# A change to a kernel

A Trainium2 kernel in Tile. Each change is traced through the code before it is run; then its result is given, and at the end why.

## The inputs

From the reference program:

~~~python
D_MODEL = 1024
BATCH = 1
SEQ = 512
DEPTH = 2
HEAD_DIM = 64
GMLP_WIDTH = D_MODEL // 4
GMLP_GROUPS = GMLP_WIDTH // HEAD_DIM
GMLP_CHUNK = 128
DSA_WIDTH = 3 * D_MODEL // 8
DSA_HEADS = DSA_WIDTH // HEAD_DIM
DSA_PATTERNS = ((128, 1), (512, 4), (2048, 16))
DSA_BLOCK = 64
GDN_WIDTH = D_MODEL - GMLP_WIDTH - DSA_WIDTH
GDN_HEADS = GDN_WIDTH // HEAD_DIM
GDN_CONV = 5
GDN_CHUNK = 64
ROT_DIM = HEAD_DIM // 4
ROPE_THETA = 500000.0
N_EXPERTS = 16
D_EXPERT = D_MODEL
EC_CAPACITY = 2
PLE_DIM = 256
NORM_EPS = 1e-6
MASK_VALUE = -1e30
IN_SPLITS = (GMLP_WIDTH, GMLP_WIDTH, DSA_WIDTH, DSA_WIDTH, DSA_WIDTH,
             3 * GDN_WIDTH, GDN_WIDTH, 2 * GDN_HEADS, 2 * GDN_HEADS)
IN_WIDTH = sum(IN_SPLITS)
MIX_WIDTH = GMLP_WIDTH + DSA_WIDTH + GDN_WIDTH
kernel_name = 'hybrid_bidir_encoder_block'
F32 = jnp.float32
~~~

The reference program's inputs, by name, type and shape:

~~~text
x: float32 [1, 512, 1024]
p: float32 [2, 1, 512, 256]
positions: int32 [1, 512]
g_mix: float32 [2, 1024]
w_in: float32 [2, 1024, 3224]
ln_v_g: float32 [2, 4, 64]
ln_v_b: float32 [2, 4, 64]
w_s: float32 [2, 4, 128, 128]
b_s: float32 [2, 4, 128]
q_norm_g: float32 [2, 64]
k_norm_g: float32 [2, 64]
conv_w: float32 [2, 5, 1152]
a_log: float32 [2, 2, 6]
dt_bias: float32 [2, 2, 6]
o_norm_g: float32 [2, 64]
w_out: float32 [2, 1024, 1024]
g_ffn: float32 [2, 1024]
w_router: float32 [2, 1024, 16]
w_e_gate: float32 [2, 16, 1024, 1024]
w_e_up: float32 [2, 16, 1024, 1024]
w_e_down: float32 [2, 16, 1024, 1024]
w_ple: float32 [2, 256, 1024]
g_ple: float32 [2, 1024]
g_ple_gate: float32 [2, 1024]
w_ple_gate: float32 [2, 1024, 1024]
~~~

## The kernel

This version passes the check below. Parts that the changes do not touch are left out, as marked.

~~~python
import math
from collections import deque
from contextlib import ExitStack
from itertools import chain
import numpy as np
import concourse.bass as bass
import concourse.tile as tile
from concourse import mybir
F32 = mybir.dt.float32
F32R = mybir.dt.float32r
I32 = mybir.dt.int32
AF = mybir.ActivationFunctionType
ALU = mybir.AluOpType
AX = mybir.AxisListType
PSUM = bass.MemoryType.PSUM
DRAM = bass.MemoryType.DRAM
D = 1024
S = 512
DEPTH = 2
NT = S // 128
KD = D // 128
# ... lines 22 to 24 left out
NE = 16
CAP = 64
C = 32
NCH = S // C
# ... lines 29 to 40 stand in the diff
    loc = r % C
    b = np.arange(C)
    parts = {}
    parts["ident"] = np.eye(128)
    parts["iota"] = np.broadcast_to(np.arange(1, CAP + 1)[None, :], (128, CAP))
    parts["mgt"] = same & (r[:, None] > r[None, :])
    parts["mlt"] = same & (r[:, None] < r[None, :])
# ... lines 48 to 65 stand in the diff
    parts["upto"] = r[:, None] <= r[None, :]
    parts["ones"] = np.ones((128, 128))
    off, cols = {}, []
# ... lines 69 to 74 left out
    d = np.abs(r[:, None] - (np.arange(S + 384)[None, :] - 384))
    cnt = (d <= 64).astype(np.int64) + ((d % 4 == 0) & (d <= 256)) + (d % 16 == 0)
    am = np.where(cnt > 0, np.log(np.maximum(cnt, 1)), -1e30).astype(np.float32)
    return np.ascontiguousarray(np.concatenate(cols, 1)), off, am
# ... lines 79 to 89 stand in the diff
    def __init__(self, ctx, tc, A, out, dbg=None, layers=DEPTH, stop=None):
        self.ctx, self.tc, self.nc, self.A, self.out = ctx, tc, tc.nc, A, out
        self.dbg = dbg or {}
# ... lines 93 to 95 left out
        self.cp = ctx.enter_context(tc.tile_pool(name="const", bufs=1))
        self.ps = ctx.enter_context(tc.tile_pool(name="ps", bufs=1, space=PSUM))
    def mark(self, label):
        pass
# ... lines 100 to 102 left out
    def pb(self, shape, name, dtype=F32):
        return self.ps.tile(shape, dtype, tag="b", name=name, bufs=2)
    def pc(self, shape, name, dtype=F32):
        return self.ps.tile(shape, dtype, tag="c", name=name, bufs=2)
    def pg(self, shape, name, dtype=F32):
        return self.ps.tile(shape, dtype, tag="g", name=name, bufs=4)
    def slot(self, name):
        return self.cp.tile([128, 2048], F32, tag="slot", name=name, bufs=SLOTS)
    def gslot(self, name):
        return self.cp.tile([128, 2048], F32, tag="gslot", name=name, bufs=2)
# ... lines 113 to 120 left out
    def small(self, shape, name, bufs=1):
        return self.sm.tile(shape, F32, tag="s_" + name, name=name, bufs=bufs)
    def cst(self, name):
        o, n = COFF[name]
        return self.const[:, o:o + n] if o < CKEEP else self.mconst[:, o - CKEEP:o - CKEEP + n]
    def ppar(self, l, name):
        o, n = PP[name]
        return self.pp[:, l, o:o + n]
# ... lines 129 to 135 left out
        v.tensor_scalar(x, ss, scale, eps, op0=ALU.mult, op1=ALU.add)
# ... lines 137 to 139 left out
        for _ in range(3):
# ... lines 141 to 148 left out
        v.tensor_scalar(x, ss, scale, eps, op0=ALU.mult, op1=ALU.add)
# ... lines 150 to 152 left out
        for _ in range(3):
# ... lines 154 to 156 left out
        nc, cp, A = self.nc, self.cp, self.A
        self.const = cp.tile([128, CKEEP], F32, name="cst")
        self.ident = self.cst("ident")
# ... lines 160 to 166 left out
    def setup2(self, l):
        nc, A = self.nc, self.A
        if l == 0:
            nc.scalar.dma_start(self.pp, A["pp"])
# ... lines 171 to 176 stand in the diff
        for t in tiles:
            self.nc.sync.dma_start(self.x(t), self.xsrc[:, t, :])
    def x(self, t):
        return self.xt[t // 2][:, t % 2, :]
    def trig(self):
        nc = self.nc
        v = nc.vector
        pi = self.cp.tile([128, NT], I32, name="pos_i")
# ... lines 185 to 196 left out
        c2 = float(np.float32(np.floor((two_pi - c1) * 2 ** 21) / 2 ** 21))
# ... lines 198 to 214 left out
    def split(self, hi, lo, src, scale=1.0):
        self.nc.scalar.activation(rr_(hi), src, AF.Copy, scale=scale)
# ... lines 217 to 221 left out
        ts = slice(t * 128, (t + 1) * 128)
        for half in range(2):
# ... lines 224 to 228 left out
    def wtile(self, src, cols, nk=KD):
        tv = self.slot("w")[:, :nk * cols].rearrange("p (k n) -> p k n", k=nk)
        self.nc.sync.dma_start(tv, src.rearrange("(k p) n -> p k n", p=128))
        return tv
    def wplan(self, specs):
        self.wq, self.wraw = list(specs), []
        self.wload()
    def wload(self, small=False):
        if self.wq:
            src, cols, nk = self.wq.pop(0)
            if small:
                kp = nk // 4
                raw = [self.t(1 + i % 2, [128, kp, cols], "wraw") for i in range(4)]
                for i in range(4):
                    self.nc.sync.dma_start(raw[i], src[i * kp * 128:(i + 1) * kp * 128, :]
                                           .rearrange("(k p) n -> p k n", p=128))
                self.wraw.append((raw, cols, nk))
            else:
                self.wraw.append(([self.wtile(src, cols, nk)], cols, nk))
    def wnext(self, ahead=True, small=False, gain=None, pieces=1, dve=0):
        raw, cols, nk = self.wraw.pop(0)
        n = nk * cols
        if n <= 1024:
            both = self.slot("whl")
            hi, lo = (both[:, i * 1024:i * 1024 + n] for i in range(2))
        else:
            hi, lo = self.slot("whi")[:, :n], self.slot("wlo")[:, :n]
        hi, lo = (a.rearrange("p (k n) -> p k n", k=nk) for a in (hi, lo))
        kp = nk // len(raw)
        for i, w in enumerate(raw):
            ks = slice(i * kp, (i + 1) * kp)
            step = max(kp // pieces, 1)
            for j, k in enumerate(range(0, kp, step)):
                ks = slice(i * kp + k, i * kp + k + step)
                wk = w[:, k:k + step]
                if gain is not None:
                    self.nc.gpsimd.tensor_tensor(wk, wk, gain[:, ks, None].to_broadcast([128, step, cols]), op=ALU.mult)
                self.nc.scalar.activation(rr_(hi[:, ks, :]), wk, AF.Copy)
                e = self.nc.vector if dve and j % dve == dve - 1 else self.nc.gpsimd
                e.tensor_tensor(rr_(lo[:, ks, :]), wk, hi[:, ks, :], op=ALU.subtract)
        if ahead:
            self.wload(small)
        return rr_(hi), rr_(lo)
    def mm3(self, p, lh, ll, rh, rl, first, last):
        pe = self.nc.tensor
        pe.matmul(p, lh, rh, start=first, stop=False)
        pe.matmul(p, lh, rl, start=False, stop=False)
        pe.matmul(p, ll, rh, start=False, stop=last)
    def proj_tok(self, w, t, name):
        cols = sum(hi.shape[2] for hi, _ in w)
# ... lines 279 to 285 left out
    def proj_cols(self, p, w, t, ks, k0=0):
        ts = slice(t * 128, (t + 1) * 128)
        for k in ks:
            self.mm3(p, rr_(self.xh[k // 4][:, k % 4, ts]), rr_(self.xl[k // 4][:, k % 4, ts]),
                     w[0][:, k - k0, :], w[1][:, k - k0, :], k == 0, k == KD - 1)
    def mixer(self, l):
        nc, tc, A = self.nc, self.tc, self.A
        with tc.tile_pool(name=f"mix{l}", bufs=1, reuse_waits="tile") as mp:
# ... lines 294 to 298 left out
            for tag, n, bufs in (("qk", 1024, 2), ("amask", S + 384, 1), ("wsT", 512, 1), ("mcst", CROUTE - CKEEP, 1),
                                 ("p1", 512, 3), ("p2", 512, 2)):
                for _ in range(bufs):
                    mp.tile([128, n], F32, tag=tag, name="place", bufs=bufs)
# ... lines 303 to 305 left out
            win, wo = A["w_in"][l], A["w_out"][l]
            specs = [(win[:, c:c + n], n, KD) for c, n in
                     [(C_AU, 256), (C_AU + 256, 256)]]
            specs += [(win[512 * i:512 * i + 512, C_GATE:C_GATE + 408], 408, 4) for i in range(2)]
            specs += [(win[:, c:c + n], n, KD) for c, n in
# ... lines 311 to 318 stand in the diff
                self.load_x(range(1, NT))
            xs = self.gslot("xs").rearrange("p (t d) -> p t d", t=2)
            tv = lambda name: self.slot(name).rearrange("p (k n) -> p k n", k=4)
            self.xh, self.xl = [tv("xh") for _ in range(2)], [tv("xl") for _ in range(2)]
# ... lines 323 to 336 left out
            self.gmlp_out(l)
            if l == 0:
                self.trig()
            nc.scalar.dma_start(self.amask, A["amask"])
# ... lines 341 to 353 stand in the diff
            nonlocal last
            with ExitStack() as st:
                if last is not None:
                    st.enter_context(self.tc.issue_after(last))
                r = next(gen, None)
            ins = self.nc.cur_bb.bb.instructions
            k = len(ins) - 1
            while ins[k] is not last and ins[k].engine != self.nc.tensor.engine:
                k -= 1
            last = ins[k]
            return r
# ... lines 365 to 372 stand in the diff
                return
            owed += r
            while owed > OWED:
                r = piece(fill)
# ... lines 377 to 379 left out
    def attn_qk(self, l, wq):
        self.mark("attn_qk")
        nc, mp = self.nc, self.mp
        v, act, pe, pool_e = nc.vector, nc.scalar, nc.tensor, nc.gpsimd
        at = [self.slot("att") for _ in range(3)]
        qT = self.qT = [a[:, 0:2 * S].rearrange("p (e n) -> p e n", e=2) for a in at]
# ... lines 386 to 398 left out
        gT = self.small([128, 2], "gT")
        pool_e.tensor_scalar(gT[:, 0:1], self.ppar(l, "qk_g")[:, 0:1], 0.125, None, op0=ALU.mult)
        pool_e.tensor_copy(gT[:, 1:2], self.ppar(l, "qk_g")[:, 1:2])
# ... lines 402 to 442 left out
        self.wload(small=True)
# ... lines 444 to 448 left out
        nc, A = self.nc, self.A
        v, act, pe, pool_e = nc.vector, nc.scalar, nc.tensor, nc.gpsimd
# ... lines 451 to 485 left out
        self.yTa = [ya_[:, 0], ya_[:, 1]]
# ... lines 487 to 500 left out
    def attn_v(self, l, wv):
        self.mark("attn_v")
        for t in range(NT):
            p = self.pb([128, 384], "vp")
            for i in range(2):
                self.mark("attn_v")
                for k in (4 * i, 4 * i + 2):
                    self.proj_cols(p, wv[i], t, range(k, k + 2), 4 * i)
                    yield 1.0
                self.qk_rest()
            for j in range(3):
                self.nc.scalar.activation(self.vat[j][:, t, :], p[:, 128 * j:128 * j + 128], AF.Copy)
    def core(self, l):
# ... lines 514 to 516 left out
        self.yTb = yb
        PTs = {}
        def first(j, t, hp):
# ... lines 520 to 561 left out
    def gate_decay(self, l):
        self.mark("gate")
        nc, A, mp = self.nc, self.A, self.mp
        v, act, pe, pool_e = nc.vector, nc.scalar, nc.tensor, nc.gpsimd
# ... lines 566 to 605 left out
        self.tap("beta", beta)
        gs = self.small([128, 2, NT, 6], "gs")
# ... lines 608 to 638 stand in the diff
        v, act, pe, pool_e = nc.vector, nc.scalar, nc.tensor, nc.gpsimd
        KQT = self.KQT = self.one([128, 3, NCH, 64], "KQT")
# ... lines 641 to 647 stand in the diff
            wts = ahead or self.wnext()
            for b in blocks:
                self.mark("qkv")
                part, j = divmod(b, 3)
                o = 128 * (b - blocks[0])
                wh, wl = (a[:, :, o:o + 128] for a in wts)
# ... lines 654 to 657 left out
                raw = self.t(1, [128, S + 4], "raw")
# ... lines 659 to 701 left out
    def qk_norms(self, pss, ktok):
        self.mark("qkv")
        v, pool_e = self.nc.vector, self.nc.gpsimd
        rk = self.rk = self.small([128, NT, 12], "rk")
        nk = self.nk = self.small([128, NT, 6], "nk")
        f = lambda a: a.rearrange("p t g -> p (t g)")
        ssx = self.rsqrt(f(rk), f(pss), 48, 1.0, 4 * EPS)
        v.tensor_tensor(nk, ssx.rearrange("p (t g) -> p t g", t=NT)[:, :, 0:6], rk[:, :, 0:6], op=ALU.mult)
        br = self.br = self.small([128, 2, 32], "br")
        v.memset(br[:, :, 24:32], 0.0)
        for dr in range(2):
# ... lines 713 to 724 stand in the diff
        KQT, g, rk = self.KQT, self.g, self.rk
        AT = self.AT = self.gslot("AT").rearrange("p (d m b) -> p d m b", d=2, m=32)
        pool_e.memset(AT[:, :, 24:32, :], 0.0)
# ... lines 728 to 733 stand in the diff
            for dr in range(2):
                pool_e.tensor_tensor(GC[:, dr], g[:, t, 6 * dr:6 * dr + 6, None].to_broadcast([128, 6, 32]),
                                cm[:, dr, None, :].to_broadcast([128, 6, 32]), op=ALU.mult)
            pD = self.pg([128, 2, 6, 32], "pD")
# ... lines 738 to 745 left out
            for hp in range(2):
                pG = self.pg([128, 3, 2, 32], "pG")
                lanes = slice(64 * hp, 64 * hp + 64)
                for j in range(3):
                    for c in range(4):
# ... lines 751 to 755 left out
                        pe.matmul(pG[32 * c:32 * c + 32, j], KQT[lanes, j, n, ko:ko + 32], rhs, start=True, stop=True)
                for dr in range(2):
                    Eh = E[:, dr].rearrange("p (j two) b -> p j two b", two=2)[:, :, hp, :]
# ... lines 759 to 764 stand in the diff
        v, act, pe, pool_e = nc.vector, nc.scalar, nc.tensor, nc.gpsimd
        br, AT = self.br, self.AT
        brT = self.small([128, 2, 32], "brT")
# ... lines 768 to 770 left out
        for dr in range(2):
# ... lines 772 to 782 left out
    def gdn_inv_T(self, l):
        self.mark("invT")
        v, pe, br, X = self.nc.vector, self.nc.tensor, self.br, self.X
        XT = self.XT = self.gslot("XT").rearrange("p (d m b) -> p d m b", d=2, m=32)
        for dr in range(2):
            Xd = X[:, dr] if dr == 0 else X[:, dr].rearrange("p i j -> p j i")
            v.transpose(XT[:, dr].rearrange("p m t -> p t m"), Xd)
        v.tensor_tensor(XT[:, :, 0:24], XT[:, :, 0:24], br[:, :, 0:24, None].to_broadcast([128, 2, 24, 32]), op=ALU.mult)
# ... lines 791 to 868 stand in the diff
        nc, mp = self.nc, self.mp
        v, act, pe = nc.vector, nc.scalar, nc.tensor
        o_sum = self.o_sum
        so = self.small([128, NT, 6], "so")
        ro_ = self.small([128, NT, 6], "ro_")
        self.yTc = [self.slot("yTc")[:, :3 * S].rearrange("p (j n) -> p j n", j=3) for _ in range(2)]
# ... lines 875 to 884 left out
        for t in range(NT):
            ot = o_sum[:, t, :].rearrange("p (h d) -> p h d", h=6)
            v.tensor_tensor(ot, ot, ro_[:, t, :, None].to_broadcast([128, 6, 64]), op=ALU.mult)
            v.tensor_tensor(o_sum[:, t, :], o_sum[:, t, :], self.gate[:, t, :], op=ALU.mult)
            pt = self.pc([128, 3, 128], "ycp")
            for j in range(3):
# ... lines 891 to 934 stand in the diff
        hl = ep.tile([128, NT, D], F32, tag="hl", name="hl")
        identr = ep.tile([128, 128], F32R, name="identr")
# ... lines 937 to 943 stand in the diff
        rs = ep.tile([128, NT], F32, name="rs")
        mc = ep.tile([128, 256], F32, tag="OT", name="mc", bufs=3)
        nc.scalar.dma_start(mc, A["cst"][:, CROUTE:])
# ... lines 947 to 993 left out
        v.tensor_reduce(thr, rev, axis=AX.X, op=ALU.min)
# ... lines 995 to 1000 left out
        above = ep.tile([128, 3, NE], F32, name="above")
# ... lines 1002 to 1004 left out
        pe.matmul(pr, upto, rr_(ge), start=True, stop=False)
# ... lines 1006 to 1011 left out
        slots = ep.tile([128, 2, NT, NE], F32, tag="OT", name="slots", bufs=3)
        v.tensor_tensor(slots, ge, pr, op=ALU.mult)
# ... lines 1014 to 1044 left out
        self.xe, self.OT, self.gsl = {}, {}, {}
        def gather(qd):
# ... lines 1047 to 1052 left out
            xe = self.gslot("xe").rearrange("p (k n) -> p k n", k=KD)
            for pi in (0, 1):
                self.xe[2 * qd + pi] = xe[:, :, 128 * pi:128 * pi + 128]
            for kp in range(4):
# ... lines 1057 to 1067 stand in the diff
                v.tensor_copy(rr_(affr[:, :, :, 0]), aff)
                v.tensor_tensor(rr_(affr[:, :, :, 1]), aff, affr[:, :, :, 0], op=ALU.subtract)
                v.tensor_copy(rr_(rsr[:, :, 0]), rs)
                v.tensor_tensor(rr_(rsr[:, :, 1]), rs, rsr[:, :, 0], op=ALU.subtract)
            for pi in (2 * qd, 2 * qd + 1):
                s0 = 128 * (pi % 2)
# ... lines 1074 to 1087 left out
                v.tensor_reduce(gsl[0:64, 0:1], pgs[0:64, 0:2], axis=AX.X, op=ALU.add)
                v.tensor_reduce(gsl[64:128, 0:1], pgs[64:128, 2:4], axis=AX.X, op=ALU.add)
                v.tensor_reduce(gsl[:, 3:4], pgs[:, 4:6], axis=AX.X, op=ALU.add)
# ... lines 1091 to 1097 stand in the diff
                ring.remove("slot")
# ... lines 1099 to 1118 stand in the diff
                self.mark("experts")
                wt = [etile(ws[ei][q * 256:(q + 1) * 256, :]) for ei in range(2)]
                for k in range(2):
                    kk = q * 2 + k
# ... lines 1123 to 1149 left out
        for pi in range(NE // 2):
# ... lines 1151 to 1167 left out
            sg = ep.tile([128, 1024], F32, tag="sg", name="sg", bufs=1)
# ... lines 1169 to 1174 left out
            hid = ep.tile([128, 1024], F32, tag="hid", name="hid", bufs=1)
            hidT = ep.tile([128, KD, 128], F32, tag="hidT", name="hidT", bufs=2)
# ... lines 1177 to 1183 left out
            if pi == 5:
                for part in (hh, hl):
                    for t in range(NT):
                        pool_e.tensor_tensor(self.x(t), self.x(t), part[:, t, :], op=ALU.add)
            self.mark("experts")
            for nh in range(2):
# ... lines 1190 to 1196 stand in the diff
            pY = [self.pg([128, 512], "pY") for _ in range(2)]
            run(gemm([A["w_e_down"][l, i] for i in es_], hidT, pY))
            yh = ep.tile([128, 1024], F32, tag="yh", name="yh", bufs=1)
            yl = ep.tile([128, 1024], F32, tag="yl", name="yl", bufs=1)
# ... lines 1201 to 1216 left out
        yh = ep.tile([128, 1024], F32, tag="yh", name="yh", bufs=1)
        yl = ep.tile([128, 1024], F32, tag="yl", name="yl", bufs=1)
        for c in range(4):
            self.mark("experts")
            cs = slice(256 * c, 256 * c + 256)
            pY = self.pg([128, 256], "pY")
            for half in range(2):
                rows = slice(512 * half, 512 * half + 512)
# ... lines 1225 to 1231 stand in the diff
                        pe.matmul(pY[64 * ei:64 * ei + 64, :], hidT[:, 4 * half + k, 64 * ei:64 * ei + 64],
                                  wt[ei][:, k, :], start=(half + k == 0), stop=(half * k == 3))
            act.activation(rr_(yh[:, cs]), pY, AF.Copy, scale=gsl[:, 0:1])
            v.scalar_tensor_tensor(rr_(yl[:, cs]), pY, gsl[:, 0:1], yh[:, cs], op0=ALU.mult, op1=ALU.subtract)
            self.mark("scatter")
            for t in range(NT):
# ... lines 1238 to 1240 left out
                xv = self.x(t)[:, cs]
                v.tensor_tensor(xv, p, xv, op=ALU.add)
                junk = ep.tile([128, 256], F32, tag="hid", name="junk", bufs=1)
# ... lines 1244 to 1256 left out
        v.tensor_reduce(ssum, sq2, axis=AX.X, op=ALU.add)
# ... lines 1258 to 1298 left out
def layout(inp):
    f = {k: np.asarray(a) for k, a in inp.items()}
    L = DEPTH
    pp = np.concatenate([
        f["conv_w"].reshape(L, 5, 9, 128).transpose(3, 0, 2, 1).reshape(128, L, 45),
# ... lines 1304 to 1310 stand in the diff
    arrays = {
        "x": f["x"], "positions": f["positions"],
        "pT": f["p"][:, 0].transpose(0, 2, 1),
# ... lines 1314 to 1319 left out
    }
    return {k: np.ascontiguousarray(a) for k, a in arrays.items()}
def kernel(**inputs):
# ... lines 1323 to 1329 stand in the diff
    with tile.TileContext(nc, schedule_with_timeline_sim=True) as tc, ExitStack() as ctx:
        K(ctx, tc, A, out).run()
    r = run_bass_kernel_spmd(nc, [{f"in_{k}_dram": a for k, a in arrays.items()}], core_ids=[0])
    return r.results[0]["out_0_dram"]
~~~

## The check

Each version is built for the chip and then run in the instruction-level simulator with its race detector on. The run must end, and the outputs must be finite and agree with the reference within bounds. A version can fail by a data race, a semaphore race, a deadlock, NaN or inf, wrong values, a read of memory that it has not written, or a refusal by the build. The simulator fills memory that was never written with NaN and refuses most reads of bytes that still belong to an earlier tile. Tile gives a tile its slot at its first write; tiles of one tag take their slots in the order in which the code first writes them, while other ready work may be reordered; a deadlock over slots is found when the kernel is built.

## Change 1, to the kernel above

~~~diff
--- before.py
+++ after.py
@@ -29,12 +29,11 @@
 EPS = 1e-6
 THETA = 500000.0
 C_AU, C_BQ, C_CQ, C_GATE, C_A = 0, 512, 1664, 2816, 3200
-SLOTS = 12
+SLOTS = 11
+WX = 5
 OWED = 0.5
-INIT = 3
-FILLS = (1.9, 1.5, 1.1)
+FILLS = (1.0, 1.0, 1.0)
 QKV_BLOCKS = ((4, 5), (2, 3), (0, 1), (6, 7), (8,))
-WO_COLS = ((0, 384), (384, 384), (768, 256))
 def shape_constants():
     r = np.arange(128)
     same = (r[:, None] // C) == (r[None, :] // C)
@@ -48,18 +47,13 @@
     parts["cmask"] = np.stack([loc[:, None] <= b[None, :], loc[:, None] >= b[None, :]], 1)
     parts["negm"] = np.stack([np.where(b[None, :] >= loc[:, None], 0.0, -30000.0),
                               np.where(b[None, :] <= loc[:, None], 0.0, -30000.0)], 1)
-    lane = np.arange(64)
-    eg = np.zeros((128, 2, 2, 2, 64))
+    parts["mle"] = same & (r[:, None] <= r[None, :])
+    parts["mge"] = same & (r[:, None] >= r[None, :])
     ci = np.zeros((128, 4, 64))
-    for half in range(2):
-        for par in range(2):
-            inc = (r // C) == (2 * half + par)
-            eg[:, half, 0, par] = inc[:, None] & (loc[:, None] <= lane[None, :] % C)
-            eg[:, half, 1, par] = inc[:, None] & (loc[:, None] >= lane[None, :] % C)
     for c in range(4):
         ci[:, c] = ((r // C) == c)[:, None]
-    parts["egm"] = eg
     parts["cim"] = ci
+    parts["eye2"] = np.tile(np.eye(64), (2, 1))
     parts["bones"] = np.stack([r < 64, r >= 64], 1)
     parts["invf"] = np.broadcast_to(
         (np.float32(THETA) ** (-np.arange(8, dtype=np.float32) * np.float32(2.0) / np.float32(16)))[None, :], (128, 8))
@@ -79,11 +73,14 @@
 CONST, COFF, AMASK = shape_constants()
 CROUTE = CONST.shape[1] - 256
 CKEEP = 128 + CAP
-PP = {"conv": (0, 45), "b_s": (45, 4), "qk_g": (49, 2), "g_ffn": (51, 8), "g_pg": (59, 8)}
-PPW = 67
+PP = {"conv": (0, 45), "b_s": (45, 4), "qk_g": (49, 2), "g_ffn": (51, 8), "g_pg": (59, 8), "g_exp": (67, 8)}
+PPW = 75
 PR = {"ln_g": (0, 256), "ln_b": (256, 256), "q_g": (512, 64), "k_g": (576, 64), "o_g": (640, 64),
       "a_log": (704, 12), "dt": (716, 12), "g_ple": (728, 1024), "g_mix": (1752, 1024)}
 PRW = 2776
+def every(n, kk):
+    o = 128 * n * (kk // n) + kk % n
+    return slice(o, o + 127 * n + 1, n)
 def rr_(ap):
     return ap.bitcast(F32R)
 class K:
@@ -171,6 +168,7 @@
         self.mconst = self.one([128, CROUTE - CKEEP], "mcst")
         nc.scalar.dma_start(self.mconst, A["cst"][:, CKEEP:CROUTE])
         self.amask = self.one([128, S + 384], "amask")
+        self.eye2 = self.cst("eye2")
     def new_x(self):
         self.xt = [self.slot("x").rearrange("p (t d) -> p t d", t=2) for _ in range(2)]
     def load_x(self, tiles):
@@ -311,8 +309,7 @@
                      [(C_CQ + 128 * b[0], 128 * len(b)) for b in QKV_BLOCKS]
                      + [(C_BQ + 256 * i, 256) for i in range(3)]]
             specs += [(win[512 * i:512 * i + 512, C_BQ + 768:C_BQ + 1152], 384, 4) for i in range(2)]
-            specs += [(wo[0:640, c:c + n], n, 5) for c, n in WO_COLS]
-            specs += [(wo[640:1024, 512 * i:512 * i + 512], 512, 3) for i in range(2)]
+            specs += [(wo[:, 256 * i:256 * i + 256], 256, KD) for i in range(4)]
             self.wplan(specs)
             wuv = [self.wnext()]
             if l == 0:
@@ -341,13 +338,12 @@
             self.attn_qk(l, wq)
             self.gdn_inv_T(l)
             wv = [self.wnext(small=True), self.wnext()]
-            other = chain(self.attn_v(l, wv), self.core(l), self.w_out_first(l))
+            other = chain(self.attn_v(l, wv), self.core(l))
             self.interleave(self.gdn_scan(l), other)
             for _ in other:
                 pass
-            self.wo2 = [self.wnext() for _ in range(2)]
             self.gdn_out(l)
-        self.w_out_last(l)
+        self.w_out(l)
     def in_order(self):
         last = None
         def piece(gen):
@@ -365,8 +361,6 @@
         return piece
     def interleave(self, lead, fill):
         piece, owed = self.in_order(), 0.0
-        for _ in range(INIT):
-            piece(fill)
         while True:
             r = piece(lead)
             if r is None:
@@ -608,31 +602,24 @@
         v.tensor_copy(gs[:, 0], g[:, :, 0:6])
         for t in range(NT):
             v.tensor_copy(gs[:, 1, NT - 1 - t, :], g[:, t, 6:12])
-        egm = self.cst("egm").rearrange("p (h d e l) -> p h d e l", h=2, d=2, e=2)
         cim = self.cst("cim").rearrange("p (c l) -> p c l", c=4)
-        pe_all = self.pg([128, 240], "pexp")
-        pEG = pe_all[:, 0:96].rearrange("p (t c h) -> p t c h", t=NT, c=4)
-        pDC = pe_all[:, 96:192].rearrange("p (t c d j) -> p t c d j", t=NT, c=4, d=2)
-        pDD = pe_all[:, 192:240].rearrange("p (d t h) -> p d t h", d=2, t=NT)
-        for half in range(2):
-            for par in range(2):
-                cc = 2 * half + par
-                lanes = slice(64 * half, 64 * half + 64)
-                pe.matmul(pEG[lanes, :, cc, :], egm[:, half, 0, par, :], gs[:, 0], start=True, stop=True)
-                pe.matmul(pEG[lanes, :, 3 - cc, :], egm[:, half, 1, par, :], gs[:, 1], start=True, stop=True)
+        pe_all = self.pg([128, 192], "pexp")
+        pDC = pe_all[:, 0:96].rearrange("p (t c d j) -> p t c d j", t=NT, c=4, d=2)
+        pDD = pe_all[:, 96:192].rearrange("p (i d t h) -> p i d t h", i=2, d=2, t=NT)
         for c in range(4):
             for par in range(2):
                 lanes = slice(64 * par, 64 * par + 64)
                 for dr in range(2):
                     pe.matmul(pDC[lanes, :, 3 - c if dr else c, dr, :], cim[:, c, :], gs[:, dr, :, par::2],
                               start=True, stop=True)
-        pe.matmul(pDD[:, 0], self.cst("mgt"), g[:, :, 0:6], start=True, stop=True)
-        pe.matmul(pDD[:, 1], self.cst("mlt"), g[:, :, 6:12], start=True, stop=True)
-        ex = self.small([128, 240], "ex")
+        for i, masks in enumerate((("mgt", "mlt"), ("mle", "mge"))):
+            for dr in range(2):
+                pe.matmul(pDD[:, i, dr], self.cst(masks[dr]), g[:, :, 6 * dr:6 * dr + 6], start=True, stop=True)
+        ex = self.small([128, 192], "ex")
         act.activation(ex, pe_all, AF.Exp)
-        self.EG = ex[:, 0:96].rearrange("p (n j e) -> p n j e", j=3, e=2)
-        self.DC = ex[:, 96:192].rearrange("p (n d j) -> p n d j", d=2, j=3)
-        self.DD = ex[:, 192:240].rearrange("p (d t h) -> p d t h", d=2, t=NT)
+        self.DC = ex[:, 0:96].rearrange("p (n d j) -> p n d j", d=2, j=3)
+        self.DD, self.DE = (ex[:, 96 + 48 * i:144 + 48 * i].rearrange("p (d t h) -> p d t h", d=2, t=NT)
+                            for i in range(2))
         self.g, self.beta = g, beta
     def gdn_qkv(self, l):
         nc, A, mp = self.nc, self.A, self.mp
@@ -641,7 +628,7 @@
         conv = self.ppar(l, "conv").rearrange("p (b k) -> p b k", k=5)
         pss = self.pg([128, NT, 12], "pss")
         vtok = self.vtok = self.one([128, NT, 384], "vtok")
-        ktok = self.gslot("ktok")[:, :NT * 384].rearrange("p (t n) -> p t n", t=NT)
+        ktok = self.ktok = self.one([128, NT, 384], "ktok")
         bones = self.cst("bones")
         late, ahead = [], None
         for blocks in QKV_BLOCKS:
@@ -713,12 +700,6 @@
             v.tensor_tensor(br[:, dr, 0:24].rearrange("p (t h) -> p t h", t=NT), self.beta[:, :, 6 * dr:6 * dr + 6],
                             rk[:, :, 0:6], op=ALU.mult)
             v.tensor_tensor(self.DD[:, dr], self.DD[:, dr], rk[:, :, 0:6], op=ALU.mult)
-        self.kdec = [self.one([128, NT, 6, 64], f"kdec{dr}") for dr in range(2)]
-        for t in range(NT):
-            kt = ktok[:, t, :].rearrange("p (h d) -> p h d", h=6)
-            for dr in range(2):
-                pool_e.tensor_tensor(self.kdec[dr][:, t], kt, self.DD[:, dr, t, :, None].to_broadcast([128, 6, 64]),
-                                     op=ALU.mult)
     def gdn_chunk(self, l):
         nc, mp = self.nc, self.mp
         v, act, pe, pool_e = nc.vector, nc.scalar, nc.tensor, nc.gpsimd
@@ -728,6 +709,7 @@
         QKm = self.QKm = self.one([128, 2, 24, 32], "QKm")
         cm = self.cst("cmask").rearrange("p (d b) -> p d b", d=2)
         ng = self.cst("negm").rearrange("p (d b) -> p d b", d=2)
+        cim = self.cst("cim").rearrange("p (c l) -> p c l", c=4)
         for t in range(NT):
             self.mark("chunk")
             GC = self.t(1, [128, 2, 6, 32], "GC")
@@ -759,6 +741,19 @@
                     o = 6 * t + hp
                     v.tensor_tensor(AT[:, dr, o:o + 5:2, :], pG[:, :, 0, :], Eh, op=ALU.mult)
                     v.tensor_tensor(QKm[:, dr, o:o + 5:2, :], pG[:, :, 1, :], Eh, op=ALU.mult)
+            for m in range(2):
+                pT = self.pg([128, 2, 2, 3, 32], "pT")
+                for e in range(2):
+                    for par in range(2):
+                        pe.matmul(pT[64 * par:64 * par + 64, e], cim[:, 2 * m + e, :], GC[:, :, par::2, :],
+                                  start=True, stop=True)
+                ET = self.t(4, [128, 2, 2, 3, 32], "ET")
+                act.activation(ET, pT, AF.Exp)
+                kq = KQT[:, :, 4 * t + 2 * m:4 * t + 2 * m + 2, :].rearrange("p j e s -> p j (e s)")
+                kq = kq.rearrange("p j (b s) -> p j b s", s=32)
+                for dr in (1, 0):
+                    pool_e.tensor_tensor(kq[:, :, 0::3, :] if dr else kq[:, :, 1:3, :], kq[:, :, 1:3, :],
+                                         ET[:, :, dr].rearrange("p e j s -> p j e s"), op=ALU.mult)
     def gdn_inv(self, l):
         self.mark("inv")
         nc, mp = self.nc, self.mp
@@ -791,78 +786,115 @@
     def gdn_scan(self, l):
         nc, mp = self.nc, self.mp
         v, act, pe, pool_e = nc.vector, nc.scalar, nc.tensor, nc.gpsimd
-        KQT, XT, QKm, kdec, vtok, EG, DC = self.KQT, self.XT, self.QKm, self.kdec, self.vtok, self.EG, self.DC
+        KQT, XT, QKm, vtok, ktok, DC = self.KQT, self.XT, self.QKm, self.vtok, self.ktok, self.DC
         o_sum = self.o_sum = self.gslot("o_sum")[:, :NT * 384].rearrange("p (t n) -> p t n", t=NT)
-        fl = lambda a: a.rearrange("p h d -> p (h d)")
-        St, St1 = None, None
-        quad = ((0, 0), (1, 1), (0, 1), (1, 0))
-        for n in range(NCH):
+        heads = lambda a: a.rearrange("p (h d) -> p h d", h=6)
+        lanes = [slice(64 * par, 64 * par + 64) for par in range(2)]
+        rows = [slice(32 * c, 32 * c + 32) for c in range(4)]
+        U, MB, St = {}, {}, {}
+        def qT(dr, ch):
+            o = 32 * ((ch % 2) ^ dr ^ 1)
+            return KQT[:, :, ch, o:o + 32]
+        def prepare(dr, tl):
             self.mark("scan")
-            c = n % 4
-            cur = ((0, n, c, n // 4), (1, NCH - 1 - n, 3 - c, NT - 1 - n // 4))
-            kl = [slice(32 * cc, 32 * cc + 32) for _, _, cc, _ in cur]
-            ql = [slice(32 * (cc ^ 1), 32 * (cc ^ 1) + 32) for _, _, cc, _ in cur]
-            rhs = [vtok[kl[0], cur[0][3], :], vtok[kl[1], cur[1][3], :]]
-            if n:
-                pK = [self.pg([128, 3, 64], f"pK{par}") for par in range(2)]
+            kd = self.t(4, [128, 6, 64], "kd")
+            pool_e.tensor_tensor(kd, heads(ktok[:, tl, :]), self.DD[:, dr, tl, :, None].to_broadcast([128, 6, 64]),
+                                 op=ALU.mult)
+            xw = mp.tile([128, 6, 32], F32, tag="xw", name="xw", bufs=2)
+            pool_e.tensor_tensor(xw, XT[:, dr, 6 * tl:6 * tl + 6, :],
+                                 self.DE[:, dr, tl, :, None].to_broadcast([128, 6, 32]), op=ALU.mult)
+            u = U[dr, tl] = mp.tile([128, 6, 64], F32, tag="U", name="U", bufs=4)
+            w = self.t(3, [128, 6, 64], "W")
+            for out, lhs, src, s in ((w, xw, ktok, -1.0), (u, XT[:, dr, 6 * tl:6 * tl + 6, :], vtok, 1.0)):
+                p = self.pg([128, 6, 64], "pUW")
+                for h in range(6):
+                    for c in range(4):
+                        pe.matmul(p[rows[c], h, :], lhs[rows[c], h, :], src[rows[c], tl, h * 64:(h + 1) * 64],
+                                  start=True, stop=True)
+                act.activation(out, p, AF.Copy, scale=s)
+            yield
+            for c2 in ((0, 1), (2, 3)):
+                self.mark("scan")
+                if dr:
+                    c2 = [3 - c for c in c2]
+                ps = {c: self.pg([128, 480], "pP") for c in c2}
                 for j in range(3):
-                    for par, dr in quad:
-                        _, ch, cc, tl = cur[dr]
-                        o = 64 * (cc // 2)
-                        hp = slice(64 * par, 64 * par + 64)
-                        pe.matmul(pK[par][o:o + 64, j, :], KQT[hp, j, ch, :], St[hp, dr, j, :], start=True, stop=True)
-                tm = self.t(1, [128, 6, 64], "tm")
-                for par in range(2):
-                    v.tensor_tensor(tm.rearrange("p (j e) d -> p j e d", e=2)[:, :, par, :], pK[par],
-                                    EG[:, n, :, par, None].to_broadcast([128, 3, 64]), op=ALU.mult)
-                rr = self.t(2, [128, 384], "rr")
-                for dr, ch, cc, tl in cur:
-                    v.tensor_tensor(rr[kl[dr], :], vtok[kl[dr], tl, :], fl(tm[kl[dr]]), op=ALU.subtract)
-                rhs = [rr[kl[0], :], rr[kl[1], :]]
-                yield FILLS[0]
-                self.mark("scan")
-            pV = self.pg([128, 6, 64], "pV")
+                    for par in range(2):
+                        h = 2 * j + par
+                        for c, p in ps.items():
+                            pe.matmul(p[lanes[par], 64 * j:64 * j + 64], w[rows[c], h, :], kd[rows[c], h, :],
+                                      start=True, stop=True)
+                        for c, p in ps.items():
+                            pe.matmul(p[lanes[par], 384 + 32 * j:416 + 32 * j], w[rows[c], h, :],
+                                      QKm[rows[c], dr, 6 * tl + h, :], start=True, stop=True)
+                        for c, p in ps.items():
+                            pe.matmul(p[lanes[par], 192 + 64 * j:256 + 64 * j], kd[rows[c], h, :], u[rows[c], h, :],
+                                      start=True, stop=True)
+                for c, p in ps.items():
+                    ch = 4 * tl + c
+                    n = NCH - 1 - ch if dr else ch
+                    mb = MB[dr, n] = mp.tile([128, 2, 3, 64], F32, tag="MB", name="MB", bufs=10)
+                    act.activation(mb[:, 1].rearrange("p j d -> p (j d)"), p[:, 192:384], AF.Copy)
+                    for j in range(3):
+                        v.scalar_tensor_tensor(mb[:, 0, j, :], self.eye2, DC[:, n, dr, j:j + 1],
+                                               p[:, 64 * j:64 * j + 64], op0=ALU.mult, op1=ALU.add)
+                    q = qT(dr, ch)
+                    v.tensor_tensor(q, p[:, 384:480].rearrange("p (j s) -> p j s", j=3), q, op=ALU.add)
+                yield
+        def step(n):
+            self.mark("scan")
+            for dr in range(2):
+                mb, s0 = MB.pop((dr, n)), St[dr, n]
+                p = self.pg([128, 3, 64], f"pS{dr}")
+                for j in range(3):
+                    for par in range(2):
+                        pe.matmul(p[lanes[par], j, :], mb[lanes[par], 0, j, :], s0[lanes[par], j, :],
+                                  start=True, stop=True)
+                s1 = St[dr, n + 1] = mp.tile([128, 3, 64], F32, tag="St", name="St", bufs=12)
+                v.tensor_tensor(s1, p, mb[:, 1], op=ALU.add)
+        def output(dr, tl, first):
+            self.mark("scan")
+            o = heads(o_sum[:, tl, :])
+            u = U.pop((dr, tl))
+            pu = self.pg([128, 6, 64], "pOu")
             for h in range(6):
-                for dr, ch, cc, tl in cur:
-                    pe.matmul(pV[kl[dr], h, :], XT[kl[dr], dr, 6 * tl + h, :],
-                              rhs[dr][:, h * 64:(h + 1) * 64], start=True, stop=True)
-            vn = self.t(3, [128, 6, 64], "vn")
-            for dr in range(2):
-                act.activation(vn[kl[dr]], pV[kl[dr]], AF.Copy)
-            yield FILLS[1]
-            self.mark("scan")
-            if n < NCH - 1:
-                St1 = self.t(4, [128, 2, 3, 64], "St")
-                if n:
-                    pool_e.tensor_tensor(St1, St, DC[:, n, :, :, None].to_broadcast([128, 2, 3, 64]), op=ALU.mult)
-                pS = [self.pg([128, 3, 64], f"pS{dr}") for dr in range(2)]
-                for j in range(3):
-                    for par, dr in quad:
-                        _, ch, cc, tl = cur[dr]
-                        pe.matmul(pS[dr][64 * par:64 * par + 64, j, :], kdec[dr][kl[dr], tl, 2 * j + par, :],
-                                  vn[kl[dr], 2 * j + par, :], start=True, stop=True)
-                for dr in range(2):
-                    if n:
-                        v.tensor_tensor(St1[:, dr], St1[:, dr], pS[dr], op=ALU.add)
-                    else:
-                        v.tensor_copy(St1[:, dr], pS[dr])
-                St = St1
-            pO = self.pg([128, 6, 64], "pO")
-            for h in range(6):
-                for dr, ch, cc, tl in cur:
-                    pe.matmul(pO[ql[dr], h, :], QKm[kl[dr], dr, 6 * tl + h, :], vn[kl[dr], h, :],
+                for c in range(4):
+                    pe.matmul(pu[rows[c], h, :], QKm[rows[c], dr, 6 * tl + h, :], u[rows[c], h, :],
                               start=True, stop=True)
-            tmp = self.t(2, [128, 384], "tmp") if n >= NCH // 2 else None
-            for dr, ch, cc, tl in cur:
-                od = o_sum[kl[dr], tl, :]
-                if n == 0:
-                    v.tensor_copy(od, fl(pO[ql[dr]]))
-                elif n < NCH // 2:
-                    v.tensor_tensor(od, fl(pO[ql[dr]]), fl(tm[ql[dr]]), op=ALU.add)
-                else:
-                    v.tensor_tensor(tmp[kl[dr], :], fl(pO[ql[dr]]), fl(tm[ql[dr]]), op=ALU.add)
-                    pool_e.tensor_tensor(od, tmp[kl[dr], :], od, op=ALU.add)
-            yield FILLS[2]
+            if first:
+                act.activation(o, pu, AF.Copy)
+            else:
+                v.tensor_tensor(o, pu, o, op=ALU.add)
+            pq = [self.pg([128, 3, 64], f"pOq{par}") for par in range(2)]
+            for j in range(3):
+                for c in range(4):
+                    ch = 4 * tl + c
+                    s0 = St[dr, NCH - 1 - ch if dr else ch]
+                    for par in range(2):
+                        pe.matmul(pq[par][rows[c], j, :], qT(dr, ch)[lanes[par], j, :], s0[lanes[par], j, :],
+                                  start=True, stop=True)
+            for par in range(2):
+                v.tensor_tensor(o[:, par::2, :], pq[par], o[:, par::2, :], op=ALU.add)
+        def group(g):
+            for dr, tl in ((0, g), (1, NT - 1 - g)):
+                yield from prepare(dr, tl)
+        for dr in range(2):
+            St[dr, 0] = mp.tile([128, 3, 64], F32, tag="St", name="St", bufs=12)
+            pool_e.memset(St[dr, 0], 0.0)
+        for _ in group(0):
+            yield FILLS[0]
+        for g in range(NT):
+            ahead = group(g + 1) if g < NT - 1 else iter(())
+            for i in range(4):
+                if 4 * g + i < NCH - 1:
+                    step(4 * g + i)
+                    yield FILLS[1]
+                for _ in range(2):
+                    if next(ahead, 0) is None:
+                        yield FILLS[0]
+            for dr, tl in ((0, g), (1, NT - 1 - g)):
+                output(dr, tl, g < NT // 2)
+                yield FILLS[2]
         self.tap("o_sum", o_sum)
     def gdn_out(self, l):
         self.mark("gdn_out")
@@ -891,44 +923,29 @@
                 pe.transpose(pt[:, j, :], o_sum[:, t, j * 128:(j + 1) * 128], self.ident)
             ts = slice(t * 128, (t + 1) * 128)
             self.split(self.yTc[0][:, :, ts], self.yTc[1][:, :, ts], pt)
-    def w_out_first(self, l):
+    def w_out(self, l):
         self.new_x()
         self.load_x(range(NT))
-        for c0, cols in WO_COLS:
+        ys = [(self.yTa, 0), (self.yTa, 1)] + [(self.yTb, k) for k in range(3)] + [(self.yTc, k) for k in range(3)]
+        for c in range(4):
             wh, wl = self.wnext()
             for t in range(NT):
-                self.mark("w_out1")
-                p = self.pb([128, cols], "op")
+                self.mark("w_out")
+                p = self.pb([128, 256], "op")
                 ts = slice(t * 128, (t + 1) * 128)
-                for k in range(5):
-                    if k == 3:
-                        yield cols / 265
-                        self.mark("w_out1")
-                    y, kk = (self.yTa, k) if k < 2 else (self.yTb, k - 2)
-                    self.mm3(p, rr_(y[0][:, kk, ts]), rr_(y[1][:, kk, ts]), wh[:, k, :], wl[:, k, :], k == 0, k == 4)
-                xv = self.x(t)[:, c0:c0 + cols]
+                for k, (y, kk) in enumerate(ys):
+                    self.mm3(p, rr_(y[0][:, kk, ts]), rr_(y[1][:, kk, ts]), wh[:, k, :], wl[:, k, :], k == 0, k == KD - 1)
+                xv = self.x(t)[:, 256 * c:256 * c + 256]
                 self.nc.vector.tensor_tensor(xv, p, xv, op=ALU.add)
-                yield cols / 400
-    def w_out_last(self, l):
-        self.mark("w_out2")
-        w = self.wo2
-        for t in range(NT):
-            for half in range(2):
-                p = self.pb([128, 512], "op")
-                ts = slice(t * 128, (t + 1) * 128)
-                for k in range(3):
-                    self.mm3(p, rr_(self.yTc[0][:, k, ts]), rr_(self.yTc[1][:, k, ts]), w[half][0][:, k, :],
-                             w[half][1][:, k, :], k == 0, k == 2)
-                xv = self.x(t)[:, half * 512:half * 512 + 512]
-                self.nc.vector.tensor_tensor(xv, p, xv, op=ALU.add)
-            if "x_mix" in self.dbg:
+        if "x_mix" in self.dbg:
+            for t in range(NT):
                 self.nc.sync.dma_start(self.dbg["x_mix"][:, t, :], self.x(t))
     def moe(self, l):
         nc, tc, A = self.nc, self.tc, self.A
         v, act, pe, pool_e = nc.vector, nc.scalar, nc.tensor, nc.gpsimd
         self.mark("router")
         ep = self.sm = self.ctx2.enter_context(tc.tile_pool(name=f"moe{l}", bufs=1, reuse_waits="tile"))
-        for tag, kb, bufs in (("wx", 8, 3), ("hid", 4, 1), ("hidT", 4, 2), ("yl", 4, 1), ("sg", 4, 1), ("yh", 4, 1)):
+        for tag, kb, bufs in (("wx", 8, WX), ("hid", 4, 1), ("hidT", 4, 2), ("yl", 4, 1), ("sg", 4, 1), ("yh", 4, 1)):
             for _ in range(bufs):
                 ep.tile([128, 256 * kb], F32, tag=tag, name="place", bufs=bufs)
         hh = ep.tile([128, NT, D], F32, tag="hh", name="hh")
@@ -937,7 +954,7 @@
         pool_e.tensor_copy(identr, self.ident)
         wr = ep.tile([128, KD, NE], F32, name="wr")
         nc.scalar.dma_start(wr, A["w_router"][l].rearrange("(k p) n -> p k n", p=128))
-        gT = self.ppar(l, "g_ffn")
+        gT, gE = self.ppar(l, "g_ffn"), self.ppar(l, "g_exp")
         pool_e.tensor_tensor(wr, wr, gT[:, :, None].to_broadcast([128, KD, NE]), op=ALU.mult)
         xT = [self.slot("xT").rearrange("p (k n) -> p k n", k=4) for _ in range(2)]
         ss = ep.tile([128, NT], F32, name="ss")
@@ -1057,11 +1074,11 @@
                 self.mark("gather")
                 for kk in (2 * kp, 2 * kp + 1):
                     p = self.pb([128, 4 * CAP], "xep")
-                    ks = slice(kk * 128, (kk + 1) * 128)
+                    ks = every(2, kk)
                     for t in range(NT):
                         pe.matmul(p, rr_(hh[:, t, ks]), OHf[:, t, :], start=(t == 0), stop=False)
                         pe.matmul(p, rr_(hl[:, t, ks]), OHf[:, t, :], start=False, stop=(t == NT - 1))
-                    act.activation(xe[:, kk, :], p, AF.Copy, scale=gT[:, kk:kk + 1])
+                    act.activation(xe[:, kk, :], p, AF.Copy, scale=gE[:, kk:kk + 1])
                 yield
             self.mark("gather")
             if qd == 0:
@@ -1091,7 +1108,7 @@
                 v.tensor_scalar(gsl[:, 1:2], gsl[:, 3:4], 0.5, None, op0=ALU.mult)
                 v.tensor_tensor(gsl[:, 2:3], gsl[:, 1:2], gsl[:, 3:4], op=ALU.mult)
                 self.OT[pi], self.gsl[pi] = OT, gsl
-        ring = deque(["wx"] * 3 + [(("hid", 1), ("hidT", 2)), (("hidT", 2), ("yl", 1)), (("sg", 1), ("yh", 1)), "gslot"]
+        ring = deque(["wx"] * WX + [(("hid", 1), ("hidT", 2)), (("hidT", 2), ("yl", 1)), (("sg", 1), ("yh", 1)), "gslot"]
                      + ["slot"] * SLOTS)
         def taken(n, back=False):
             for _ in range(n):
@@ -1099,20 +1116,18 @@
                 if back:
                     ring.append("slot")
         def etile(src):
+            src = src.rearrange("(p k) n -> p k n", k=2)
             tag = ring.popleft()
             if tag in ("slot", "wx"):
                 ring.append(tag)
             if isinstance(tag, tuple):
                 tv = [ep.tile([128, D], F32, tag=name, name="wy", bufs=bufs) for name, bufs in tag]
                 for k in range(2):
-                    nc.sync.dma_start(tv[k], src[128 * k:128 * k + 128, :])
+                    nc.sync.dma_start(tv[k], src[:, k, :])
                 return tv
-            if tag == "slot":
-                tv = self.wtile(src, D, nk=2)
-            else:
-                tv = (self.gslot("wz") if tag == "gslot" else
-                      ep.tile([128, 2 * D], F32, tag="wx", name="wx", bufs=3)).rearrange("p (k n) -> p k n", k=2)
-                nc.sync.dma_start(tv, src.rearrange("(k p) n -> p k n", p=128))
+            tv = (self.slot("w") if tag == "slot" else self.gslot("wz") if tag == "gslot" else
+                  ep.tile([128, 2 * D], F32, tag="wx", name="wx", bufs=WX)).rearrange("p (k n) -> p k n", k=2)
+            nc.sync.dma_start(tv, src)
             return [tv[:, k, :] for k in range(2)]
         def gemm(ws, lhs, pt):
             for q in range(4):
@@ -1190,7 +1205,7 @@
                 p = self.pc([128, 4, 128], "htp")
                 for k in range(4):
                     kk = nh * 4 + k
-                    pe.transpose(p[:, k, :], hid[:, kk * 128:(kk + 1) * 128], self.ident)
+                    pe.transpose(p[:, k, :], hid[:, every(2 if pi < NE // 2 - 1 else 4, kk)], self.ident)
                 act.activation(hidT[:, nh * 4:nh * 4 + 4, :], p, AF.Copy)
             if pi == NE // 2 - 1:
                 break
@@ -1225,7 +1240,7 @@
                 wt = []
                 for ei in range(2):
                     w = self.half("wd")
-                    nc.sync.dma_start(w, A["w_e_down"][l, es_[ei]][rows, cs].rearrange("(k p) n -> p k n", p=128))
+                    nc.sync.dma_start(w, A["w_e_down"][l, es_[ei]][rows, cs].rearrange("(p k) n -> p k n", k=4))
                     wt.append(w)
                 for k in range(4):
                     for ei in range(2):
@@ -1304,7 +1319,8 @@
         f["b_s"].transpose(2, 0, 1),
         np.tile(np.stack([f["q_norm_g"], f["k_norm_g"]], 2), (1, 2, 1)).transpose(1, 0, 2),
         f["g_ffn"].reshape(L, 8, 128).transpose(2, 0, 1),
-        f["g_ple_gate"].reshape(L, 8, 128).transpose(2, 0, 1)], axis=2)
+        f["g_ple_gate"].reshape(L, 8, 128).transpose(2, 0, 1),
+        f["g_ffn"].reshape(L, 4, 128, 2).transpose(2, 0, 1, 3).reshape(128, L, 8)], axis=2)
     pr = np.concatenate([
         f["ln_v_g"].reshape(L, 256), f["ln_v_b"].reshape(L, 256), f["q_norm_g"], f["k_norm_g"], f["o_norm_g"],
         f["a_log"].reshape(L, 12), f["dt_bias"].reshape(L, 12), f["g_ple"], f["g_mix"]], axis=1)
@@ -1323,7 +1339,7 @@
     import concourse.bacc as bacc
     from concourse.bass_utils import run_bass_kernel_spmd
     arrays = layout(inputs)
-    nc = bacc.Bacc("TRN2", target_bir_lowering=False, num_devices=1)
+    nc = bacc.Bacc("TRN2", target_bir_lowering=False, num_devices=1, dynamic_dma_scratch_size=256)
     A = {k: nc.dram_tensor(f"in_{k}_dram", a.shape, mybir.dt.from_np(a.dtype), kind="ExternalInput").ap()
          for k, a in arrays.items()}
     out = nc.dram_tensor("out_0_dram", (1, S, D), F32, kind="ExternalOutput").ap()
~~~

### Trace

1. Hunks in order.
- Constants: `SLOTS` 12 to 11, `WX = 5`, `FILLS` changed, `INIT` and `WO_COLS` gone.
- Masks: `egm` (512 columns) gone; `mle`, `mge`, `eye2` (128+128+64) added.
- `g_exp` added to `pp`; `every` added; `self.eye2` view.
- `w_out` specs: four of [1024, 256]; `w_out_first`/`w_out_last` become one `w_out`, called after the mixer pool closes.
- Gate: `pexp` 192 columns, `EG` replaced by `DE`.
- `ktok` moves from `gslot` to `one`; `kdec` gone.
- Chunk: `pT`, `ET`, in-place writes of `KQT`.
- Scan rewritten with tags `xw`, `U`, `MB`, `St`, `t(3)`, `t(4)`, and `pg`.
- MoE: `wx` has 5 buffers; rows are permuted through `every` and `(p k)`.
- Bacc: DMA scratch 256.

2. Masks. `mle` as lhsT gives out[m] = sum of g over r<=m in the same chunk, the inclusive sum that `egm` gave; `mge` is the mirror. `pDD[:, i, dr]` has 24 columns; 96+2*48=192, and `ex` is split at 96 and 144 with the same (d t h) order. `DC` keeps its order. `EG` has no remaining printed reader. `eye2` is [128,64], sits before `upto` and `ones`, so it falls in `mconst`, whose DMA is issued two lines before the view. The printed users of `egm` are all removed.

3. Does `KQT` hold q where the new code thinks? In the old scan k sat on lanes 32*cc and q on cc^1, within output base 64*(cc//2). So an even chunk is (k,q) and an odd chunk (q,k). A pair gives blocks k,q,q,k. `kq[:, :, 1:3, :]` is q. With dr=1 first, blocks 0 and 3 (k) get q times `ET[..1]`; then dr=0 scales blocks 1 and 2 in place. `qT`: dr 0, even ch: 32*(0^0^1)=32; odd: 0. dr 1, even: 0; odd: 32. All match the stored blocks.

4. Is k still wanted after being overwritten? The printed reads of k in `KQT` are the `pG` matmuls of the same tile t, emitted earlier, and Tile orders the write behind them. The scan now takes k from `ktok`. `gdn_inv` has lines left out; what it prints reads `br`, `AT`. `GC` must still hold the gated masks after the left-out lines 738 to 745; those cannot be read.

5. `pT`: lhsT `cim[:, 2m+e]` is 128x64, rhs 2*3*32=192 columns, total 384 fp32, one bank. The value is the chunk's sum of g times `loc<=b`, then Exp: the inclusive decay per query. `ET[:, :, dr]` rearranged to p j e s matches [128,3,2,32]. The operands are all SBUF on GpSimd; the PSUM read is ScalarE's. Legal.

6. Scan algebra. Old: vn = X(v - EG*K S); S' = DC*S + kdec^T vn. New: `xw` scales `XT` per partition t by `DE`, so w = -X(EG*K), u = Xv. `kd` is ktok times `DD`, and `DD` still receives rk. The old K was used without rk in `pK`, and `ktok` needed rk in `kdec`, so both are raw k. `p[.., 64j]` = w^T kd; as lhsT in `step` it gives kd^T w S. `eye2*DC` is added by DVE with one PSUM input. `p[.., 192+64j]` = kd^T u. w^T QKm is [64,32], added to q^T. Output is (q+QKm^T w) S + QKm^T u, the same function.

7. Widths: 192+192+96=480 columns, 1920 bytes, within a bank. Output rows are now `rows[c]` directly, and `o_sum` is at the same lanes.

8. PSUM row tiles. In `pP` each bank belongs to one c, so only one row group writes it, to both column halves. `pOq` has one bank per par, one row group each. `pUW` and `pOu` send row group c to quadrant c only; `pS` sends row half par to quadrants of that half. The Trainium skill on PSUM measures the collision for row tiles into one bank and quadrant; different quadrants never share here. Its tiling quotation is stricter (same bank at all), yet old `pV` wrote two row groups into one bank at different quadrants and that kernel passes this same check, so the checker's rule permits it.

9. First and last trips. `group(0)` gives 8 `MB` (n=0..3, both directions). g=0, i=0: step 0 frees 2; two nexts allocate 2 (live 8). i=1: step 1 leaves 6; the next two advance `c2` (2,3), adding 2 (live 8), and start dr 1. i=2: step 2 leaves 6, two nexts add 4: live 10. i=3: step 3 leaves 8, generator ends. Does a strict ring fail, since the 14th `MB` would wait for the 4th, read in step 3? Allocation is from a free pool, so a slot freed by an earlier step serves. Limit 10 holds exactly.

10. `St`: output(g) reads n=4g..4g+3, while 4g+4 exists: 10 tiles of 12; for g=3 step 15 is skipped and states 12..15 exist. dr 1, tl=3-g, ch=4tl+c: 15-ch lies in 4g..4g+3. `U`: two of group g, two of g+1, limit 4. `W` and `kd` live within one prepare; old `St`/`St1` show `t(4)` carried state with 384 floats.

11. Generator: `next(ahead, 0) is None` holds for a bare yield and gives 0 at exhaustion; `iter(())` too. Outer yields are numbers, so `r is None` means end. g=0,1 write `o_sum` tiles 0,3,1,2 first; g=2,3 add to 2,1,3,0. Each is written before being added to.

12. `pg` has 4 banks; `output` holds at most 3, prepare 2, step 2. Releases precede in program order.

13. Slots at `w_out`: yTa, yTb 2, yTc 2, x 2, raw, hi, lo, next raw. With yTa as one slot that is 11. The next hi takes the freed raw, and the next lo waits on matmuls already emitted. Where `ya_` and `yb` are allocated is left out, so whether they outlive the mixer pool, and the attention-phase slot count with 11, cannot be settled. `gslot`: AT, XT, o_sum and others, with ktok removed, fewer than before.

14. Space. Mixer adds 6144 (ktok) +6144 (U) +1536 (xw) +15360 (MB) +9216 (St) = 38400 bytes. Released: kdec 12288, slot 8192, scratch 16384-256=16128 where the default is 16 KiB, mcst 768, ex 192: 37568. The net is about +0.9 KiB with `pp`; the total cannot be formed. MoE adds 16384 and gains 24320: fits. Only sync and scalar DMAs are printed, so the small scratch is not exercised there.

15. MoE. `etile` puts row 256q+2p+k at partition p; kk=2q+k. `every(2,kk)` starts at 256q+k, step 2, 128 elements: last kk=7 gives 769..1023. `g_exp` reshape (4,128,2) matches. For pi=7, `every(4,kk)` starts 512*half+k, step 4, matching `(p k) n` with k=4; kk=7 ends at 1023. `wx` bufs are WX at all sites.

16. `w_out` row order: yTa 256, yTb 384, yTc 384 = 1024 = 8 k-tiles; start at k=0, stop at 7. Specs are popped in order after the wv pair.

17. Weighing. No printed line gives a fault. The riskiest access is the in-place decay of q over k in `KQT`, closed by `o = 32 * ((ch % 2) ^ dr ^ 1)` and the dr order `(1, 0)`. Residual risk: mixer space and slot pressure with 11. The forecast is a pass.

Verdict before the run: it passes the check (chance of passing: 77 in 100).

### Result

The version deadlocked.

~~~text
DeadlockException: Deadlock detected!
Tile wlo_2211 (needed by I-2213, InstTensorTensor from kernel.py::266) is waiting for a slot of tag 'slot' of pool 'const' (bufs=11); all of that tag's slots are held by att_1606, att_1607, att_1608, whi_2192, whi_2210, wlo_2193, xh_100, xh_99, xl_101, xl_102, yTa_1560.
Tile xw_2834 (needed by I-2835, InstTensorTensor from kernel.py::804) is waiting for a slot of tag 'xw' (without tag= or offset=, a tile's tag is its name) of pool 'mix0' (bufs=2); all of that tag's slots are held by xw_2411, xw_2625.
Tile kd_2832 (needed by I-2833, InstTensorTensor from kernel.py::801) is waiting for a slot of tag 't4' of pool 'mix0' (bufs=2); all of that tag's slots are held by kd_2409, kd_2623.
If the tiles on a line above must be live at the same time, raise bufs= for their tag or give some of them another tag.
  line 1346, in kernel: with tile.TileContext(nc, schedule_with_timeline_sim=True) as tc, ExitStack() as ctx:
~~~

## Trying a fix

`wlo_2211` finds tag `slot` full: three `att`, two `xh`, two `xl`, `yTa_1560`, `whi_2192`, `wlo_2193` and `whi_2210` make eleven, and it is the twelfth. It is the low half made by the second call in `wv = [self.wnext(small=True), self.wnext()]`. `attn_v` reads both pairs and all of `xh` and `xl`, and `core` comes after it, so nothing is freed. `SLOTS = 11` set this off; step 13 left this phase unsettled. The `xw` and `kd` lines are likely consequences: `in_order` puts the second `prepare` behind the projection that reads `wv[1]`. A repair can house that half elsewhere. Raising `SLOTS` costs 8192 bytes in a nearly unchanged space total. `gslot` has a buffer to lend: `XT` holds one, and `o_sum` is first written in `output`.

~~~diff
--- before.py
+++ after.py
@@ -244,5 +244,5 @@
             else:
                 self.wraw.append(([self.wtile(src, cols, nk)], cols, nk))
-    def wnext(self, ahead=True, small=False, gain=None, pieces=1, dve=0):
+    def wnext(self, ahead=True, small=False, gain=None, pieces=1, dve=0, lend=False):
         raw, cols, nk = self.wraw.pop(0)
         n = nk * cols
@@ -251,5 +251,5 @@
             hi, lo = (both[:, i * 1024:i * 1024 + n] for i in range(2))
         else:
-            hi, lo = self.slot("whi")[:, :n], self.slot("wlo")[:, :n]
+            hi, lo = self.slot("whi")[:, :n], (self.gslot if lend else self.slot)("wlo")[:, :n]
         hi, lo = (a.rearrange("p (k n) -> p k n", k=nk) for a in (hi, lo))
         kp = nk // len(raw)
@@ -338,5 +338,5 @@
             self.attn_qk(l, wq)
             self.gdn_inv_T(l)
-            wv = [self.wnext(small=True), self.wnext()]
+            wv = [self.wnext(small=True), self.wnext(lend=True)]
             other = chain(self.attn_v(l, wv), self.core(l))
             self.interleave(self.gdn_scan(l), other)
~~~

Eleven `slot` tiles and one `gslot` tile now hold the phase, with no added space. The prefetched raw weight waits for `attn_v`, as it did with twelve slots. The new risk is `o_sum`, which waits for the lent buffer. Before `output` the scan yields 6 + 10 = 16 times, and `attn_v` needs 16 pieces, so its last read is likely emitted first. Left-out users of either tag and the unknown space total remain. Chance of passing: 73 in 100.

The patched version passed the check.

The run confirms that the lent `gslot` buffer ends the deadlock and that the rest of the version passes; the patched version was not run on a chip. The patch cures the fault for the check. It gives up the free `gslot` buffer: `o_sum` now waits for `attn_v` to finish reading `wlo`. The match of 16 yields to 16 pieces rests on left-out lines of `interleave`, and no run tested that order alone.

## Why change 1 failed

The rule comes from the message: the tiles of one tag that must be live together cannot outnumber its `bufs`. Each `wv` block has 4 x 384 = 1536 columns, more than the 1024 up to which `wnext` puts both halves in one tile, so each block takes two. Before the change, `SLOTS = 12` fitted this phase exactly.

On a chip. The build stops while the instructions are being ordered, so no program exists and nothing reaches a chip.

The trace in hindsight. Step 13 went wrong. It counted slots only in `w_out`, reached 11, and said that the attention-phase count with 11 cannot be settled. Most of that count was printed: `at = [self.slot("att") for _ in range(3)]`, two `xh` and two `xl`, and two `wnext` calls that take four slots. That makes eleven without `yTa`, which `w_out` reads later; `ya_[:, 0], ya_[:, 1]` suggests one more slot. The change lowers the constant by exactly one, which called for a count at every phase with live tiles. Step 17 said that no printed line gives a fault, though these lines fill the tag before `yTa` is counted. It also ranked slot pressure as residual risk, named the `KQT` decay as the riskiest access and forecast a pass, so its weighing was wrong too. The same step 13 lists the `gslot` users `AT`, `XT` and `o_sum` but does not ask when each is live; that question shows the spare buffer that the patched version lends. The `MB` count of step 9 and the `St` count of step 10 hold.

To carry over. When a change lowers the `bufs` of a shared tag, or makes more of its tiles live together, count the tiles live at each phase of the kernel, including both halves of split weights that are all built before their first complete use, and not only at the phase that the change rewrites.
